# A change to a kernel

A Trainium2 kernel in raw Bass. Each change is traced through the code before it is run; then its result is given, and at the end why.

## The inputs

From the reference program:

~~~python
D_MODEL = 1024
BATCH = 1
SEQ = 512
DEPTH = 1
CHUNK = 64
GROUP_W = 512
N_GROUPS = 3
D_MIX = N_GROUPS * GROUP_W
H_A = 4
DH_A = GROUP_W // H_A
CONV_K = 4
POOL_WINDOWS = (2, 4, 8, 16)
N_POOL = len(POOL_WINDOWS)
DC_B = GROUP_W // N_POOL
H_C = 4
DH_C = GROUP_W // H_C
N_MEM = 256
EPS = 1e-6
_SIZES = (2 * GROUP_W, GROUP_W, GROUP_W, GROUP_W, 2 * H_A, GROUP_W, GROUP_W, GROUP_W, GROUP_W)
N_IN = sum(_SIZES)
_OFFS = tuple(int(v) for v in np.cumsum(_SIZES)[:-1])
SG_CHUNK = 128
SG_WIDTH = D_MODEL
SG_GROUPS = 8
SG_GROUP_DIM = SG_WIDTH // SG_GROUPS
GLA_HEADS = 4
GLA_KEY_DIM = D_MODEL // 2
GLA_VAL_DIM = D_MODEL
GLA_HEAD_K = GLA_KEY_DIM // GLA_HEADS
GLA_HEAD_V = GLA_VAL_DIM // GLA_HEADS
GLA_GATE_RANK = 16
GLA_GATE_TEMP = 16.0
GLA_CHUNK = 64
D_FF = 4 * D_MODEL
LN_EPS = 1e-5
DEEPNORM_ALPHA = (2.0 * DEPTH) ** 0.25
DEEPNORM_BETA = (8.0 * DEPTH) ** -0.25
D_IN = sum(SPLITS)
SPLIT_POINTS = [int(s) for s in np.cumsum(SPLITS)[:-1]]
def setup_inputs(seed=0):
    out = dict(first_inputs(seed))
    for name, value in second_inputs(seed + 1).items():
        if name != "x":
            out[name + "_2"] = value
    return out
def setup_inputs(seed=0):
    import zlib
    import numpy as np
    out = dict(_drawn_inputs(seed))
    spreads = {}
    factors = {'conv_b': 8.0,
     'mem_norm_g': 8.0,
     'b_in_2': 6.169,
     'sg_ln_g_2': 53.465,
     'sg_ln_b_2': 200.0,
     'sg_b_s_2': 6.223,
     'gla_w_gate2_2': 3.219,
     'gla_b_gate_2': 7.963,
     'gla_norm_g_2': 6.806,
     'ln1_b_2': 2.818,
     'ln2_b_2': 2.738,
     'pool_scale': 2.736,
     'mlstm_norm_g': 2.744}
    for name, (base, spread) in spreads.items():
        noise = np.random.default_rng([zlib.crc32(name.encode()), seed]).standard_normal(out[name].shape)
        drawn = base * np.exp(spread * noise) if base else spread * noise
        out[name] = __import__('jax').numpy.asarray(drawn.astype(out[name].dtype))
    for name, factor in factors.items():
        out[name] = (out[name] * factor).astype(out[name].dtype)
    return out
~~~

## The kernel

This version passes the check below. Parts that the changes do not touch are left out, as marked.

~~~python
import numpy as np
P = 128
S = 512
D = 1024
TT = S // P
KC = D // P
NMEM = 256
MT = NMEM // P
H = 4
GW = 512
RMS_EPS = 1e-6
LN_EPS = 1e-5
SCALE = float(P) ** -0.5
ALPHA = 2.0 ** 0.25
TEMP = 16
THIN = 16
STACK = 6 * THIN
# ... lines 18 to 20 left out
K1 = 1024
DV = 256
WARM_UP = 18
PAD = 8
# ... lines 25 to 27 left out
M1, M5, M6, M4, M3, M7, M2 = range(7)
# ... lines 29 to 36 left out
LN2_ORDER = (2, 3, 0, 1)
# ... lines 38 to 41 left out
def block_list(a):
# ... lines 43 to 67 left out
    low = 5 * D
    fm("q2", w_in2, 2 * D, D // 2)
    fm("k2", w_in2, 2 * D + D // 2, D // 2)
    tm("a_v", w_in2, D, D, (0, 1))
    fm("a_u", w_in2, 0, D)
    fm("g_a", w_in2, low + 16, D)
    fm("r", w_in2, 4 * D, D)
    fm("g_b", w_in2, low + 16 + D, D)
    fm("ff1", w_ff1, 0, 256)
    return blocks
def two_blocks(nc, a, out, x1_spill, m_spill, s_spill):
# ... lines 79 to 89 left out
    for n, (_, name, _) in enumerate(blocks):
# ... lines 91 to 96 left out
    def at(name, shape, offset, dt=f32):
        return nc.alloc_sbuf_tensor_at(name, shape, dt, offset=offset)
    def place(name, shape, dt=f32, size=4):
        n = int(np.prod(shape[1:])) * size
        t = at(name, shape, top[0], dt)
        top[0] += (n + 31) // 32 * 32
        return t
    RAW = [place(f"w_raw{i}", [P, 2048]) for i in range(2)]
    WH = [place(f"w_hi{i}", [P, 2048], f32r) for i in range(2)]
    WL = [place(f"w_lo{i}", [P, 2048], f32r) for i in range(2)]
    XS = top[0]
    top[0] += 32 * K1
    TURNED = top[0]
    TH = place("act_t_hi", [P, KC, S], f32r)
    TL = place("act_t_lo", [P, KC, S], f32r)
    A = top[0]
    top[0] += 88 * K1 + 64
    IDENT = place("ident", [P, P])
    TRIU = place("triu", [P, P])
    ONES = place("ones", [P, P])
    ROWS = place("reversed_rows", [P, 1], mybir.dt.uint32)
    VC = place("vector_columns_sb", [P, P + 2 + H + 2 * KC])
    THIN_RAW = place("thin_w_raw", [P, KC, THIN])
# ... lines 120 to 122 left out
    PINV = place("pool_edge", [P, 4, 16])
    NHALF = place("minus_half", [P, H])
    SSQ = place("mean_squares", [P, 16])
    RST = place("rstd", [P, 16])
    RTMP = place("rstd_tmp", [P, H])
    G8 = place("gates", [P, TT, 2 * H])
    LF = place("log_f", [P, TT, H])
    GT1 = place("gate_tmp", [P, TT, H])
    GG = place("i_minus_F", [P, TT, H])
    FS = place("F", [P, TT, H])
    FLOOR = place("den_floor", [P, TT, H])
    RDEN_PLACE = top[0]
    RDEN = place("den", [P, TT])
    NMR = at("minus_mean_times_rstd", [P, TT], RDEN_PLACE)
    SMX_PLACE = top[0]
    SMX = place("neg_max", [P, H])
    LNE = at("ln_epsilon", [P, 1], SMX_PLACE)
# ... lines 140 to 145 stand in the diff
    WL.append(at("w_lo2", [P, 2048], A + 48 * K1, f32r))
    WH.append(at("w_hi3_first", [P, 2048], TURNED, f32r))
    WL.append(at("w_lo3_first", [P, 2048], TURNED + 8 * K1, f32r))
# ... lines 149 to 153 left out
    MEM = at("mem", [P, MT, D], A + 32 * K1)
# ... lines 155 to 168 left out
    EE = at("decay", [P, H * S], XS)
# ... lines 170 to 172 left out
    QEC = at("q_decayed_right_halves", [P, H * S // 2], XS + 8 * K1)
    KE = at("k_decayed", [P, H * S], XS + 16 * K1)
    KEP = at("k_decayed_left_halves", [P, H * S // 2], XS + 16 * K1)
# ... lines 176 to 180 left out
    QKL = at("decayed_products", [P, H * S // 2], XS + 16 * K1)
# ... lines 182 to 184 left out
    SC = at("gla_scores", [P, H * TT, P], XS + 24 * K1)
    SCL = at("gla_scores_lo", [P, H, TT, P], XS + 24 * K1, f32r)
    RES = at("residual", [P, TT, D], A)
    XN = at("x_normed", [P, TT, D], A + 16 * K1)
    Y = at("y", [P, 12, S], A + 16 * K1)
# ... lines 190 to 200 left out
    XR = [[at(f"x_t_raw{u}{m}", [P, KC, 256], o + 8 * K1 * m) for m in range(2)] for u, o in enumerate((A + 16 * K1, A))]
    VOR = [at(f"w_vo_sums{i}", [P, 2048], o) for i, o in
           enumerate((A + 80 * K1 + 64, A + 32 * K1, A + 56 * K1, A + 64 * K1))]
    YOR = [at(f"w_out_sums{i}", [P, 2048], o) for i, o in enumerate((A + 56 * K1, A + 72 * K1))]
    VM_RAW = at("w_raw_vm0", [P, 2048], A + 64 * K1 + 64)
    VO0 = [at(f"w_vo_first_{s}", [P, 2048], XS + 8 * K1 * i, f32r) for i, s in enumerate(("hi", "lo"))]
    VOH, VOL = ([at(f"x_t_sum{i}_{s}", [P, 4, 256], o, f32r) for i, o in enumerate(places)]
                for s, places in (("hi", (XS, XS + 8 * K1, A + 76 * K1, A + 80 * K1)),
                                  ("lo", (XS + 4 * K1, XS + 12 * K1, XS + 12 * K1, A + 84 * K1))))
    FG = at("final_g_all", [P, D], A + 80 * K1 + 64)
    WG2 = at("w_gate2_repeated", [STACK, S], A + 84 * K1 + 64)
    PROB = [at(f"probs{i}", [P, H, NMEM], A + 56 * K1 + 4 * K1 * i) for i in range(2)]
    UP = at("u_padded", [P, 4, PAD + S], A + 40 * K1)
    PW = [at(f"pool_sum{i}", [P, PAD + S], A + 49 * K1 + 2560 * i) for i in range(2)]
    POOLW = at("pool_w_sb", [P, 4, P], A + 64 * K1)
    POOLWL = at("pool_w_lo", [P, 4, P], A + 64 * K1, f32r)
    POOLWH = at("pool_w_hi", [P, 4, P], A + 66 * K1, f32r)
# ... lines 218 to 223 stand in the diff
    K2 = at("k2", [P, H * S], A + 24 * K1)
    CUM = at("cum", [P, H * S], A + 32 * K1)
    V2 = at("v2", [P, TT, D], A + 40 * K1)
    V2H = at("v2_hi", [P, TT, D], A + 16 * K1, f32r)
    V2L = at("v2_lo", [P, TT, D], A + 40 * K1, f32r)
    SCH = at("gla_scores_hi", [P, H, TT, P], A + 32 * K1, f32r)
    VH = at("v_hat", [P, TT, D], A + 56 * K1)
    R = at("r_silu", [P, KC, S], A + 56 * K1)
    BV = at("b_v_all", [P, D], A + 72 * K1)
    WST = at("w_s_t", [P, 8, P], A + 72 * K1)
    BAV = at("b_av_all", [P, D], A + 76 * K1)
    BS = at("b_s_all", [P, 8, P], A + 76 * K1)
    ALT = at("a_low_t_hi_lo_hi", [STACK, S], A + 86 * K1 + 64, f32r)
    WG2S = at("w_gate2_hi_hi_lo", [STACK, S], A + 32 * K1, f32r)
    SGG = at("sg_g_all", [P, D], A + 80 * K1)
    SGB = at("sg_b_all", [P, D], A + 84 * K1)
    STATE = at("gla_state", [P, H, 256], A + 80 * K1)
    OJ = at("gla_o", [P, D], A + 84 * K1)
    L1G = at("ln1_g_all", [P, D], A + 72 * K1)
# ... lines 243 to 248 left out
    OLEFT = (XS, TURNED, TURNED + 8 * K1, TURNED + 16 * K1, XS + 24 * K1, A + 24 * K1)
    OLH, OLL = ([at(f"m_left{i}_{s}", [P, 4, 256], o + d, f32r) for i, o in enumerate(OLEFT)] for s, d in (("hi", 0), ("lo", 4 * K1)))
    OSUM = at("m_sum", [P, 4, 256], TURNED + 24 * K1)
# ... lines 252 to 257 left out
    UPH = [at(f"w_ff1_hi{i}", [P, 4, 256], o, f32r) for i, o in
           enumerate((base + 16 * K1, base + 20 * K1, base + 24 * K1, base + 28 * K1, A + 80 * K1))]
    UPL = [at(f"w_ff1_lo{i}", [P, 4, 256], o, f32r) for i, o in
           enumerate((base + 32 * K1, base + 36 * K1, base + 40 * K1, base + 44 * K1, A + 84 * K1))]
    S2 = at("hidden_sum_2", [P, QUADS, 4, 256], XS + 16 * K1)
    L2G = at("ln2_g_all", [P, D], XS + 16 * K1)
    L2B = at("ln2_b_all", [P, D], XS + 20 * K1)
    MH = [WH[0], at("w_hi3", [P, 2048], XS, f32r), WH[1]]
    ML_ = [WL[0], at("w_lo3", [P, 2048], XS + 8 * K1, f32r), WL[1]]
    MRAW = [at("w_raw2", [P, 2048], TURNED), RAW[0], RAW[1], at("w_raw3", [P, 2048], TURNED + 8 * K1)]
    MX = [TURNED + 16 * K1, A + 80 * K1, TURNED + 24 * K1, XS + 24 * K1]
    MXH = [at(f"hidden_hi{i}", [P, 4, 256], o, f32r)[:, :, :] for i, o in enumerate(MX)]
    MXL = [at(f"hidden_lo{i}", [P, 4, 256], o + 4 * K1, f32r)[:, :, :] for i, o in enumerate(MX)]
# ... lines 271 to 275 left out
    C_NORM, C_MEMN, C_CW, C_CB, C_MN, C_PS = 0, 8, 16, 48, 56, 60
# ... lines 277 to 281 left out
    with ctx:
        bank = [ctx.enter_context(nc.psum_tensor(f"bank{b}", [P, 512], f32)) for b in range(8)]
        def sem(name):
            return ctx.enter_context(nc.semaphore(name))
# ... lines 286 to 301 left out
        x_hi, x_lo = sem("x_hi_done"), sem("x_lo_done")
        bank_full = [sem(f"bank_full{b}") for b in range(8)]
        bank_free = [sem(f"bank_free{b}") for b in range(8)]
# ... lines 305 to 311 stand in the diff
                                                        ("poolw", "bv", "ws_and_bs", "sg", "w_vm0", "ln"))
        m_spilled, x1_spilled, x1_back, stored = (sem(s) for s in ("m_spilled", "x1_spilled", "x1_back", "stored"))
        ones_set, zeros_set, masks_set = (sem(s) for s in ("ones_set", "zeros_set", "masks_set"))
        squared, rstd_done = sem("squares_summed"), sem("rstd_done")
# ... lines 316 to 323 left out
        pooled, yb_done, x1_done = sem("pooled"), sem("yb_done"), sem("x1_done")
        lg_min, lg_softplus = sem("logit_min"), sem("logit_softplus")
# ... lines 326 to 333 stand in the diff
        vo_sum, vo_left_hi, vo_left_lo = (sem("x_t_sums" + s) for s in ("", "_hi", "_lo"))
# ... lines 335 to 340 stand in the diff
        turn, uses, block_done = {}, [0] * 8, {}
        def full(eng, key):
            b, u = turn[key]
            eng.wait_ge(bank_full[b], u + 1)
            return bank[b]
        def free(ins, key):
            ins.then_inc(bank_free[turn[key][0]], 1)
        def drained(eng, key):
            b, u = turn[key]
            eng.wait_ge(bank_free[b], u + 1)
# ... lines 351 to 366 left out
        WO_LEFT = (M1, M2, M5, "m0", "m1", M3, M6, M7, M4)
# ... lines 368 to 380 left out
        VO_AFTER = {GATES: (M1,), GATES + 1: (M2, M5), GATES + 2: (M3, M6), GATES + 3: (M7, M4),
# ... lines 382 to 393 left out
        def left_of(i, s):
            if i == M6:
                return S2[:, s, :, :]
            m, k = {M1: (0, 0), M5: (1, 0), M4: (1, 1), M3: (0, 0), M7: (1, 1), M2: (0, 1)}[i]
# ... lines 398 to 400 left out
        vo_w = [w.rearrange("(k c p) (n f) -> k n p c f", p=P, k=2, n=2)
                for w in (a["w_in"][0][:, 2 * GW:4 * GW], a["w_in_2"][0][:, 3 * D:4 * D])]
# ... lines 403 to 499 left out
        def _(pe):
# ... lines 501 to 533 left out
            def vo_product(i, between=None):
# ... lines 535 to 542 left out
                if m == M2: pe.wait_ge(vo_copied, 8 * u + 6)
# ... lines 544 to 707 left out
            def mlstm_sums(h):
                for b in (2, 3, 4):
                    drained(pe, ("ms", h, b))
                if h == 0:
                    for i in (M2, M7, M4):
# ... lines 713 to 761 left out
            def gate_logits():
                drained(pe, "thin_low")
                pe.wait_ge(gate2_lo, 1)
                for h in range(H):
                    dst = take(4 + h, ("lg", h))
                    give(pe.matmul(dst[:, :], WG2S[:, tile_of(h)], ALT[:, :], start=True, stop=True), ("lg", h))
# ... lines 768 to 772 left out
            def gla_pairs(level, half):
# ... lines 774 to 780 left out
                dst = take(6 + half, ("lv", level, half))
                for i in range(TT):
                    c = (half * TT + i) * P
# ... lines 784 to 790 stand in the diff
                if j == 0:
                    for h in range(H):
                        drained(pe, ("kdT", h))
                    pe.wait_ge(qcum_done, 1)
# ... lines 795 to 828 left out
            def turn_row(name, done, j):
                pe.wait_ge(done, j + 1)
                for i in range(2):
                    turn_four(lambda c: RES[:, j, tile_of(4 * i + c)], (2 if name == "x1T" else 6) + i, (name, j, i))
# ... lines 833 to 856 left out
            def w_out_products():
# ... lines 858 to 863 left out
                wo_done[M2] = wo_product(1, block_w[WO + 1], 2, onto=(vo_copied, 7))
# ... lines 865 to 1062 left out
        def _(act):
            links = [0]
            def link(ins):
                links[0] += 1
                ins.then_inc(act_chain, 1)
                act.wait_ge(act_chain, links[0])
# ... lines 1069 to 1107 left out
            def vo_first_copies():
                act.wait_ge(vo_first, 2)
                for t in range(2):
                    b = bank[VO_BANK[M1] + t]
                    act.activation(V[:, 2 + t, :, 0:P], quarters(b[:, :]), ACT.Copy).then_inc(vo_copied, 1)
                    act.activation(O[:, t, :], b[:, :], ACT.Copy, scale=-1.0).then_inc(vo_copied, 1)
                    act.activation(O[:, 2 + t, :], b[:, :], ACT.Copy, scale=-1.0).then_inc(vo_copied, 1)
# ... lines 1115 to 1140 left out
            def mean_squares(dst, src, c, before=0):
                if before:
                    act.wait_ge(squared, before)
                act.activation(dst, src, ACT.Square, scale=1 / 32, accum_out=SSQ[:, c:c + 1]).then_inc(squared, 1)
            def gates_softplus():
# ... lines 1146 to 1148 left out
                act.activation(GT1[:, :, :], GT1[:, :, :], ACT.Ln, bias=1.0).then_inc(softplus_done, 1)
            def mem_values_scaled():
                for j in range(MT):
                    drained(act, ("tm", first["vm"], j))
                    act.wait_ge(rstd_done, TT + j + 1)
                    act.activation(VM[:, j, :], VM[:, j, :], ACT.Copy, scale=RST[:, j:j + 1]).then_inc(vm_scaled, 1)
            def den_floor():
                drained(act, "m_columns")
                act.activation(FLOOR[:, :, :], FLOOR[:, :, :], ACT.Exp, scale=-1.0).then_inc(floor_done, 1)
# ... lines 1158 to 1162 left out
            def mlstm_exp(h):
                act.wait_ge(ml_arg, h + 1)
                act.activation(PP[h % 2][:, :], PP[h % 2][:, :], ACT.Exp, scale=-1.0).then_inc(ml_exp, 1)
            def softmax_exp(j):
                act.wait_ge(max_done, j + 1)
                for h in range(H):
                    b = full(act, ("cs", j, h // 2))
                    ins = act.activation(PROB[j % 2][:, h, :], b[:, (h % 2) * NMEM:(h % 2 + 1) * NMEM], ACT.Exp,
                                         bias=SMX[:, h:h + 1], scale=SCALE, accum_out=SSUM[:, h:h + 1])
# ... lines 1172 to 1180 left out
            def logits_softplus():
                for f, kw in ((ACT.Abs, None), (ACT.Exp, {"scale": -1.0}), (ACT.Ln, {"bias": 1.0})):
                    for h in range(H):
# ... lines 1184 to 1186 left out
                        ins = act.activation(b[:, :], b[:, :], f, **(kw or {"bias": col(C_GATE2 + h)}))
                        if f == ACT.Ln:
                            ins.then_inc(lg_softplus, 1)
                    if f != ACT.Ln:
                        link(ins)
# ... lines 1192 to 1198 left out
            def level_exp(l):
                act.wait_ge(lv_arg, 2 * (l + 1))
                act.activation(EE[:, :], EE[:, :], ACT.Exp, scale=1 / TEMP).then_inc(lv_exp, 1)
# ... lines 1202 to 1204 left out
            def squares_o(j):
                if j:
                    full(act, ("oT", j - 1, 1))
                for h in range(H):
                    b = full(act, ("o2", j, h // 2))
                    act.activation(OJ[:, h * DV:h * DV + DV], b[:, (h % 2) * DV:(h % 2 + 1) * DV], ACT.Square,
                                   scale=1 / 16, accum_out=SSQ[:, 10 + h:11 + h]).then_inc(squared, 1)
# ... lines 1212 to 1215 left out
            def x_chunks_hi(n):
                for c in TURN_X[n]:
                    b = full(act, ("xT", c))
                    act.activation(TH[:, c, :], b[:, :], ACT.Copy, scale=col(C_NORM + c)).then_inc(t_hi, 1)
            def side(n):
                if n in (1, 2):
                    for j in (2 * n - 2, 2 * n - 1):
                        act.wait_ge(x_in[j], 16)
                        mean_squares(XN[:, j, :], RES[:, j, :], MT + j)
                if n in (2, first["u"]):
                    i = 0 if n == 2 else 1
                    act.wait_ge(thin_in, 16 * (i + 1))
                    w = THIN_W[i][:, :, :, 0:THIN]
# ... lines 1229 to 1235 stand in the diff
                    link(act.activation(q, q, ACT.Copy, scale=SCALE))
                if n == GATES:
# ... lines 1238 to 1271 left out
                if n == LV + 2 * LEVELS - 5:
                    for half in range(2): last_level_hi(half)
# ... lines 1274 to 1286 stand in the diff
                    for h in range(H):
                        b = full(act, ("kdT", h))
                        act.activation(KDTH[:, h, :, :], quarters(b[:, :]), ACT.Copy).then_inc(split_hi, 1)
# ... lines 1290 to 1305 left out
            def drain(n):
# ... lines 1307 to 1316 left out
                if name in ("q", "k"):
                    c0 = 4 if name == "k" else 0
                    for key, c in fm:
                        b = full(act, key)
                        act.activation(QK[:, c0 + c, :], b[:, :], ACT.Identity, bias=col(C_CB + c0 + c),
                                       scale=col(C_CW + 24 + c0 + c)).then_inc(conv_first, 1)
# ... lines 1323 to 1326 left out
                to = {"u": lambda c: UP[:, c, PAD:PAD + S], "z_a": lambda c: Y[:, c, :],
                      "z_b": lambda c: Y[:, 4 + c, :], "z_c": lambda c: Y[:, 8 + c, :]}.get(name)
                if to:
                    if n == ML:
                        act.wait_ge(vo_left_lo, len(VO_LEFT))
                    for key, c in fm:
                        b = full(act, key)
                        free(act.activation(to(c), b[:, :], ACT.Silu if name[0] == "z" else ACT.Copy), key)
                        if name == "u" and c == 2: pooled_hi(1)
                        if name == "z_b" and c == 0: pooled_hi(3)
                if name in ("q2", "k2"):
                    for key, c in fm:
                        b = full(act, key)
                        if name == "q2":
                            ins = act.activation(Q2[:, c * S:c * S + S], b[:, :], ACT.Identity, bias=col(C_B2 + 16 + c), scale=SCALE)
                        else:
                            ins = act.activation(K2[:, c * S:c * S + S], b[:, :], ACT.Identity, bias=col(C_B2 + 20 + c))
# ... lines 1344 to 1349 left out
                if name in ("a_u", "g_a", "r", "g_b"):
                    for key, c in fm:
                        b = full(act, key)
                        if name == "a_u":
                            free(act.activation(U[:, c, :], b[:, :], ACT.Gelu_apprx_tanh, bias=col(C_B2 + c)), key)
                        if name == "g_a":
                            act.activation(b[:, :], b[:, :], ACT.Sigmoid, bias=col(C_B2G + c)).then_inc(ga_sig, 1)
# ... lines 1357 to 1360 left out
                        if name == "g_b":
                            act.activation(b[:, :], b[:, :], ACT.Sigmoid, bias=col(C_B2G + 8 + c)).then_inc(gb_sig, 1)
# ... lines 1363 to 1389 left out
            def w_out2_operands():
# ... lines 1391 to 1402 left out
                act.activation(WL[4][:, :], WH[4][:, :].bitcast(f32), ACT.Copy, scale=-1.0).then_inc(w2_hi, 1)
# ... lines 1404 to 1407 left out
                act.activation(W2L[:, :], W2H[:, :].bitcast(f32), ACT.Copy, scale=-1.0).then_inc(w2_hi, 1)
# ... lines 1409 to 1417 left out
            def h1_normed(j):
                act.wait_ge(centered, j + 1)
                act.activation(RES[:, j, :], RES[:, j, :], ACT.Identity, bias=NMR[:, j:j + 1],
                               scale=RST[:, j:j + 1]).then_inc(h1_done, 1)
# ... lines 1422 to 1485 left out
            def mem_chunks_hi(c0, c1, s):
                act.wait_ge(memt_in[s], 16)
                for c in range(c0, c1):
                    act.activation(MEMH[:, c, :], MEMT[:, c, :], ACT.Copy, scale=col(C_MEMN + c)).then_inc(t_hi, 1)
# ... lines 1490 to 1536 left out
            def right_hi(p):
                i, s = divmod(p, QUADS)
                if i in (M1, M3, M2):
                    act.wait_ge(quad_raw[s], 16 * (VO_LOADS[s] + 1 + (M1, M3, M2).index(i)))
# ... lines 1541 to 1570 left out
            def square_sum(q, r):
                act.wait_ge(ff1_relu, 3 * (q - 1) + r + 1)
                f = ff1_quadrant(q, *((0, 0), (1, 1), (0, 1))[r])
                act.activation(f, f, ACT.Square).then_inc(f1_done, 1)
            def square_last(q):
                act.wait_ge(last_relu, q)
                f = ff1_quadrant(q, 1, 0)
                act.activation(f, f, ACT.Square).then_inc(f1_done, 1)
# ... lines 1579 to 1614 left out
            square_sum(PAIRS - 1, 2)
            for p in range(2, PRODUCTS):
# ... lines 1617 to 1625 stand in the diff
            def link(ins):
                links[0] += 1
                ins.then_inc(dve_chain, 1)
                dve.wait_ge(dve_chain, links[0])
# ... lines 1630 to 1819 left out
            def mlstm_out(h):
# ... lines 1821 to 1842 left out
                dve.wait_ge(rstd_done, MT + TT + h + 1)
# ... lines 1844 to 1942 left out
            def products(h):
# ... lines 1944 to 1953 left out
                dve.tensor_tensor(QKP[:, :], Q2[:, c], K2[:, c], ALU.mult).then_inc(lv_qk, 1)
# ... lines 1955 to 1957 left out
            def last_level_products():
                half, left, right, view = level_views(LEVELS - 1)
                dve.wait_ge(lv_exp, LEVELS)
                to = [t[:, :].rearrange("p (b t) -> p b t", t=half) for t in (QEC, QKL)]
                dve.tensor_tensor(to[0], view(Q2)[:, :, right], view(EE)[:, :, right], ALU.mult).then_inc(lv_qk, 1)
                dve.tensor_tensor(to[1], view(K2)[:, :, left], view(EE)[:, :, left], ALU.mult).then_inc(lv_qk, 1)
# ... lines 1964 to 1971 left out
            def level_operands(l):
# ... lines 1973 to 1978 left out
                dve.tensor_tensor(QEC[:, :].rearrange("p (b t) -> p b t", t=half), view(Q2)[:, :, right], view(EE)[:, :, right],
                                  ALU.mult).then_inc(lv_qk, 1)
                keys, decays = (t[:, :].rearrange("p (c r b t) -> p r c b t", r=2, b=P // (2 * half), t=2 * half)[:, :, :, :, left]
                                for t in (K2, EE))
                to = KEP[:, :].rearrange("p (c b t) -> p c b t", b=P // (2 * half), t=2 * half)
                dve.tensor_tensor(to[:, :, :, left], keys[:, 0], decays[:, 0], ALU.mult).then_inc(lv_qk, 1)
                dve.tensor_tensor(to[:, :, ::-1, 2 * half - 1:half - 1:-1], keys[:, 1], decays[:, 1], ALU.mult).then_inc(lv_qk, 1)
            def diagonal_merge(h):
# ... lines 1987 to 1991 left out
                to = SC[:, h * TT:h * TT + TT, :].rearrange("p (c r) t -> p c (r t)", r=2)
                free(dve.copy_predicated(to, mask, b[:, :].rearrange("p (c t) -> p c t", c=TT // 2)), ("lv", -1, h))
            def level_merge(l, pair):
# ... lines 1995 to 2005 left out
                to = tiles.rearrange("p c t -> p (c t)").rearrange("p (c b t) -> p c b t", c=TT, t=2 * half)[:, :, :, right]
                mask = MASK[:, l, :].rearrange("p (b t) -> p b t", t=2 * half)[:, :, right]
# ... lines 2008 to 2014 stand in the diff
                cum = CUM[:, :].rearrange("p (c t) -> p c t", t=P)
# ... lines 2016 to 2023 stand in the diff
                dve.wait_ge(chunk_hi, 2 * j + 2)
                lower(SCL[:, :, j, :], scores_of(j), SCH[:, :, j, :]).then_inc(chunk_lo, 1)
# ... lines 2026 to 2031 left out
            def gla_norm(j):
                dve.wait_ge(rstd_done, MT + TT + H + TT + TT + j + 1)
                for i in range(2):
                    b = full(dve, ("o2", j, i))
                    free(dve.tensor_tensor(OJ[:, 512 * i:512 * i + 512].rearrange("p (a b) -> p a b", a=2),
                                           b[:, :].rearrange("p (a b) -> p a b", a=2),
# ... lines 2038 to 2044 stand in the diff
                        if j == 0:
                            ins = dve.tensor_copy(STATE[:, h, :], src)
                        else:
# ... lines 2048 to 2068 left out
            def half_stats(src, j, i):
                return dve.bn_stats(BN[:, j, i, :], src[:, j, 512 * i:512 * i + 512])
            def mean_var(j):
                return dve.bn_aggr(MV[:, j, :], BN[:, j, :, :].rearrange("p a b -> p (a b)"))
            def v_norm(j):
                dve.wait_ge(av_gelu, TT + j + 1)
                half_stats(VH, j, 0)
                link(half_stats(VH, j, 1))
                mean_var(j).then_inc(ln_var, 1)
                dve.wait_ge(sg_in, 32)
                dve.wait_ge(ln_var, j + 1)
                dve.scalar_tensor_tensor(VH[:, j, :], VH[:, j, :], MV[:, j, 0:1], SGG[:, :], ALU.subtract,
                                         ALU.mult).then_inc(v_centered, 1)
                dve.wait_ge(v_centered, j + 1)
                dve.wait_ge(rstd_done, MT + TT + H + TT + j + 1)
                dve.scalar_tensor_tensor(VH[:, j, :], VH[:, j, :], RST[:, j:j + 1], SGB[:, :], ALU.mult,
# ... lines 2085 to 2091 left out
            def sg_gate(i):
                if i == 0:
                    dve.wait_ge(ws_in, 32)
                for g in (2 * i, 2 * i + 1):
                    drained(dve, fm_key("a_u", g))
                    b = full(dve, ("sg", g))
                    link(dve.tensor_tensor(quarters(b[:, :]), quarters(b[:, :]),
# ... lines 2099 to 2105 left out
            def side(n):
                if n in (1, 2):
                    for j in (2 * n - 2, 2 * n - 1):
                        dve.wait_ge(rstd_done, j + 1)
                        dve.tensor_scalar(XN[:, j, :], RES[:, j, :], RST[:, MT + j:MT + j + 1], None, ALU.mult).then_inc(x_normed, 1)
# ... lines 2111 to 2115 left out
                if n == GATES:
                    x_t_raw(0, 1)
                    x_t_raw(0, 0)
                    b, r = full(dve, "thin_gates"), slice(0, 2 * THIN)
# ... lines 2120 to 2129 stand in the diff
                if n == GATES + 1:
                    dve.wait_ge(ident_in, 16)
                    for j in range(MT):
                        dve.wait_ge(rstd_done, TT + j + 1)
                        dve.tensor_scalar(MROWS[:, j, :], IDENT[:, :], RST[:, j:j + 1], None, ALU.mult).then_inc(mem_diagonals, 1)
# ... lines 2135 to 2219 left out
            def row_stats(j, half):
                if j >= 2 and half == 1: dve.wait_ge(vo_added, WO2_ADDS + WO2_PART[P7] + j - 1)
                ins = half_stats(RES, j, half)
                if half == (1 if j < 2 else 0):
                    link(ins)
                    mean_var(j).then_inc(ln_var, 1)
            def h1_times_g(j):
                if j == 0: dve.wait_ge(ln_in, 16)
                full(dve, ("h1T", j, 1))
                dve.tensor_tensor(RES[:, j, :], RES[:, j, :], L1G[:, :], ALU.mult).then_inc(h1_done, 1)
# ... lines 2230 to 2414 left out
            def x1_scale(j):
                dve.wait_ge(fg_wg2_in, 16 * (1 + STACK // THIN))
                dve.wait_ge(rstd_done, MT + TT + H + j + 1)
                r = RES[:, j, :]
                dve.scalar_tensor_tensor(r, r, RST[:, 6 + j:7 + j], FG[:, :], ALU.mult, ALU.mult).then_inc(x1_done, 1)
# ... lines 2420 to 2503 left out
            def squares(m):
# ... lines 2505 to 2548 left out
            def rows(m, n, t):
                return RES[:, 2 * m + t, 512 * n:512 * n + 512]
            def fold(i, t, *quadrants):
                key = ("ff2", i, t)
                b = full(dve, key)
                for m, n, op in quadrants:
                    ins = dve.tensor_tensor(rows(m, n, t), rows(m, n, t), b[:, :], op)
                free(ins, key)
                drained(dve, key)
            def fold_one(t):
                key = ("ff2", M1, t)
# ... lines 2560 to 2565 left out
            def last_stats(j, n):
                link(half_stats(RES, j, n))
                mean_var(j).then_inc(ln_var, 1)
            def last_norm(j, parts=1):
# ... lines 2570 to 2583 stand in the diff
            up_lo_of(1)
            left_sum_lo(SAL[2][:, :, :], turned(H1T, 1, 1), SAH[2][:, :, :], 1)
            up_sums(2)
# ... lines 2587 to 2594 left out
            for g in range(FF1_PRODUCTS):
# ... lines 2596 to 2604 left out
                if g == 6: squares(0)
                if g == 8: squares(1)
# ... lines 2607 to 2613 left out
            for p in range(2, PRODUCTS):
# ... lines 2615 to 2623 left out
                if i == M6 and s >= 2:
                    sum_four(s)
                    fold(M5, s - 2, (1, 1, ALU.add))
                if i == M4 and s >= 2: fold(M6, s - 2, (0, 1, ALU.add))
                if i == M4 and s >= 2: sum_three(s - 2)
                if i == M3 and s < 2: sum_three(s + 2)
                if i == M3 and s >= 2: fold(M4, s - 2, (1, 0, ALU.add))
                if i == M7 and s >= 2:
                    fold(M3, s - 2, (0, 1, ALU.add))
                    half_stats(RES, s - 2, 1)
            for t in range(2):
                fold(M7, t, (1, 0, ALU.subtract), (1, 1, ALU.add))
                half_stats(RES, 2 + t, 0)
# ... lines 2637 to 2646 stand in the diff
            def link(ins):
                links[0] += 1
                ins.then_inc(pool_chain, 1)
                pool.wait_ge(pool_chain, links[0])
            def rstd(dst, src, w, mean, eps):
                if roots[0]:
                    pool.wait_ge(rstd_done, roots[0])
                roots[0] += 1
                link(pool.tensor_scalar(RTMP[:, 0:w], src, mean, eps, ALU.mult, ALU.add))
                pool.tensor_tensor(dst, RTMP[:, 0:w], NHALF[:, 0:w], ALU.pow).then_inc(rstd_done, 1)
# ... lines 2657 to 2660 left out
            link(pool.memset(NHALF[:, :], -0.5))
            for i, c in enumerate((2, 3, 4, 5, 0, 1)):
                pool.wait_ge(squared, i + 1)
                rstd(RST[:, c:c + 1], SSQ[:, c:c + 1], 1, 1.0, RMS_EPS)
# ... lines 2665 to 2677 left out
            for h in range(H):
                pool.wait_ge(ml_ss, h + 1)
                rstd(RST[:, 10:14], SSQ[:, 10:14], 4, 1 / P, RMS_EPS)
# ... lines 2681 to 2693 left out
            load_all(BV[:, :], a["b_in_2"][0, 3 * D:4 * D], bv_in)
            for j in range(TT):
                pool.wait_ge(squared, MT + TT + j + 1)
                rstd(RST[:, 6 + j:7 + j], SSQ[:, 6 + j:7 + j], 1, 1.0, RMS_EPS)
            pool.wait_ge(x1_done, TT)
            pool.dma_start(x1_spill.rearrange("(j p) n -> p j n", p=P), RES[:, :, :]).then_inc(x1_spilled, 16)
            pool.memset(LNE[:, :], LN_EPS).then_inc(ones_set, 1)
# ... lines 2701 to 2707 left out
            load_all(BAV[:, :], a["b_in_2"][0, D:2 * D], bv_in)
# ... lines 2709 to 2716 left out
            for j in range(TT):
                pool.wait_ge(ln_var, j + 1)
                rstd(RST[:, j:j + 1], MV[:, j, 1:2], 1, 1.0, LN_EPS)
# ... lines 2720 to 2737 left out
            pool.dma_start(RES[:, :, :], x1_spill.rearrange("(j p) n -> p j n", p=P)).then_inc(x1_back, 16)
# ... lines 2739 to 2743 left out
            for j in range(TT):
# ... lines 2745 to 2747 left out
                pool.wait_ge(ln_var, TT + j + 1)
                rstd(RST[:, j:j + 1], MV[:, j, 1:2], 1, 1.0, LN_EPS)
                pool.wait_ge(rstd_done, roots[0])
                pool.tensor_scalar(NMR[:, j:j + 1], MV[:, j, 0:1], RST[:, j:j + 1], -1.0, ALU.mult, ALU.mult).then_inc(centered, 1)
            for j in range(TT):
                pool.wait_ge(h1_done, TT + j + 1)
                pool.dma_start(RES[:, j, :], a["ln1_b_2"][0].partition_broadcast(P), accum_op=ALU.add).then_inc(ln_in, 16)
# ... lines 2755 to 2768 left out
        def _(sp):
# ... lines 2770 to 2780 left out
            def load_x(j):
                sp.dma_start(RES[:, j, :], a["x"][0, j * P:j * P + P, :]).then_inc(x_in[j], 16)
# ... lines 2783 to 2811 left out
            sp.wait_ge(vo_lo, vo_count(M2))
            sp.dma_start(four_chunks(VOR[1]), vo_w[0][1, 1]).then_inc(quad_raw[1], 16)
            for n in range(GATES + 3, ff1_0):
                if n == WO + 2:
# ... lines 2816 to 2819 left out
                    for i in range(STACK // THIN):
                        sp.dma_start(WG2[THIN * i:THIN * (i + 1), :], a["gla_w_gate2_2"][0]).then_inc(fg_wg2_in, 16)
# ... lines 2822 to 2876 left out
            for i, j in enumerate(LN2_ORDER[:-1]):
                sp.wait_ge(h2_done, i + 1)
                sp.dma_start(out[0, j * P:j * P + P, :], RES[:, j, :]).then_inc(stored, 16)
            j = LN2_ORDER[-1]
            for i in range(2):
                sp.wait_ge(h2_done, TT + i)
                h = slice(i * D // 2, (i + 1) * D // 2)
                sp.dma_start(out[0, j * P:j * P + P, h], RES[:, j, h]).then_inc(stored, 16)
# ... lines 2885 to 2923 left out
~~~

## The check

Each version is built for the chip and then run in the instruction-level simulator with its race detector on. The run must end, and the outputs must be finite and agree with the reference within bounds. A version can fail by a data race, a semaphore race, a deadlock, NaN or inf, wrong values, a read of memory that it has not written, or a refusal by the build. The simulator fills memory that was never written with NaN and refuses most reads of bytes that still belong to an earlier tile.

## Change 1, to the kernel above

~~~diff
--- before.py
+++ after.py
@@ -140,6 +140,7 @@
     SSUM = place("row_sum", [P, H])
     BN = place("bn", [P, TT, 2, 6])
     MV = place("mean_var", [P, TT, 2])
+    LH = place("last_half_moments", [P, 8])
     ETOT = place("exp_total", [P, H * TT])
     assert top[0] <= 229344, top[0]
     WH.append(at("w_hi2", [P, 2048], A + 40 * K1, f32r))
@@ -218,6 +219,8 @@
     UPD = at("pooled_hi", [P, 4, S], XS + 24 * K1, f32r)
     UPDL = at("pooled_lo", [P, 4, PAD + S], A + 40 * K1, f32r)
     SINK = at("squares_sink", [P, D], A + 68 * K1)
+    SINK_LAST = at("last_squares_sink", [P, 512], TURNED)
+    CENTRED = at("last_tile_centred", [P, D], TURNED + 4 * K1)
     U = at("u_gelu", [P, KC, S], A)
     WSR = at("w_s_by_source", [P, 8, P], A)
     Q2 = at("q2", [P, H * S], A + 16 * K1)
@@ -305,7 +308,7 @@
         ident_in, columns_in, tables_in, thin_in, fg_wg2_in = (
             sem(s + "_in") for s in ("ident", "columns", "tables_and_masks", "thin", "fg_and_wg2"))
         thin_hi, thin_lo = sem("thin_hi"), sem("thin_lo")
-        gate2_hi, gate2_lo, low_hi = sem("w_gate2_hi"), sem("w_gate2_lo"), sem("a_low_hi")
+        low_hi, gate2_lo = sem("w_gate2_then_a_low_hi"), sem("w_gate2_lo")
         mem_in, mb_in = [sem(f"mem_in{j}") for j in range(MT)], sem("m_all_in")
         x_in = [sem(f"x_in{j}") for j in range(TT)]
         poolw_in, bv_in, ws_in, sg_in, vm0_loaded, ln_in = (sem(s + "_in") for s in
@@ -326,8 +329,7 @@
         lv_arg, lv_exp, lv_qk = sem("level_arg"), sem("level_exp"), sem("level_operands")
         av_gelu, v_centered, vhat_done, ga_sig, gb_sig = (sem(s) for s in
                                                           ("av_gelu", "v_centered", "vhat_done", "ga_sigmoid", "gb_sigmoid"))
-        qc_exp, qcum_done, kd_arg, kd_exp, kd_done, etot_done = (sem("gla_" + s) for s in
-                                                                ("qcum_exp", "qcum", "kdec_arg", "kdec_exp", "kdec", "exp_total"))
+        gla_exps, qcum_done, kd_arg = (sem("gla_" + s) for s in ("total_queries_keys_exp", "qcum", "kd_arg_then_done"))
         split_hi, chunk_hi, chunk_lo = sem("q_c_probs_t_pooled_and_kdec_t_hi"), sem("gla_chunk_hi"), sem("gla_chunk_lo")
         m_ready = sem("m_ready")
         vo_hi, vo_lo = (sem("w_vo_" + s) for s in ("hi", "lo"))
@@ -335,6 +337,7 @@
         xr_done = sem("x_t_raw_done")
         vo_first, vo_copied, vo_added, o_done = (sem("vo_" + s) for s in ("first_product", "first_copied", "part_added", "o_sigmoid"))
         centered = sem("ln_centered")
+        last_moments, last_shift, last_squares = (sem("last_tile_" + s) for s in ("half_moments", "shift", "squares"))
         ln_var, h1_done, h2_done, f1_done = sem("ln_var"), sem("h1_done"), sem("h2_done"), sem("f1_done")
         pool_chain, dve_chain, act_chain = sem("pool_chain"), sem("dve_chain"), sem("act_chain")
         block = ctx.enter_context(nc.Block())
@@ -784,7 +787,7 @@
                     last = pe.matmul(dst[:, tile_of(i)], KEP[:, c:c + P], QEC[:, c:c + P], start=True, stop=True)
                 give(last, ("lv", level, half))
             def kdec_turn():
-                pe.wait_ge(kd_done, 1)
+                pe.wait_ge(kd_arg, 2)
                 for h in range(H):
                     turn_four(lambda j: KE[:, h * S + j * P:h * S + j * P + P], 2 + h, ("kdT", h))
             def gla_out(j):
@@ -1229,7 +1232,7 @@
                     act.activation(w, THIN_RAW[:, :, :].unsqueeze(2).to_broadcast(w.shape), ACT.Copy).then_inc(thin_hi, 1)
                 if n == LOW:
                     act.wait_ge(fg_wg2_in, 16 * (1 + STACK // THIN))
-                    act.activation(WG2S[:, :], WG2[:, :], ACT.Copy).then_inc(gate2_hi, 1)
+                    act.activation(WG2S[:, :], WG2[:, :], ACT.Copy).then_inc(low_hi, 1)
                     b = full(act, "thin_low")
                     act.activation(ALT[:, :], b[0:STACK, :], ACT.Identity, bias=VC[0:STACK, C_LOW:C_LOW + 1]).then_inc(low_hi, 1)
                     q = VC[:, C_B2 + 16:C_B2 + 20]
@@ -1274,13 +1277,13 @@
                 if n == GO - 3:
                     act.wait_ge(lv_qk, LAST_LEVEL + 6)
                     act.activation(ETOT[:, :], CUM[:, :].rearrange("p (c t) -> p c t", t=P)[:, :, P - 1], ACT.Exp,
-                                   scale=1 / TEMP).then_inc(etot_done, 1)
-                    act.activation(EE[:, :], CUM[:, :], ACT.Exp, scale=1 / TEMP).then_inc(qc_exp, 1)
+                                   scale=1 / TEMP).then_inc(gla_exps, 1)
+                    act.activation(EE[:, :], CUM[:, :], ACT.Exp, scale=1 / TEMP).then_inc(gla_exps, 1)
                 if n == GO - 2:
                     act.wait_ge(kd_arg, 1)
-                    act.activation(EE[:, :], EE[:, :], ACT.Exp, scale=1 / TEMP).then_inc(kd_exp, 1)
+                    act.activation(EE[:, :], EE[:, :], ACT.Exp, scale=1 / TEMP).then_inc(gla_exps, 1)
                 if n == GO - 1:
-                    act.wait_ge(kd_done, 1)
+                    act.wait_ge(kd_arg, 2)
                     chunk_split(0)
                     act.wait_ge(x1_spilled, 16 * 3)
                     chunk_split(1)
@@ -1617,9 +1620,19 @@
                 left_hi(p)
                 right_hi(p)
             act.wait_ge(ones_set, 3)
-            for i, j in enumerate(LN2_ORDER):
+            def last_root(j):
+                act.wait_ge(last_moments, 1)
+                drained(act, ("ff2", M2, 1))
+                act.activation(SINK_LAST[:, :], RES[:, j, 0:512], ACT.Square, bias=LH[:, 2:3], accum_out=LH[:, 6:7]).then_inc(last_squares, 1)
+                link(act.activation(LH[:, 4:5], LH[:, 5:6], ACT.Square, scale=1 / D, bias=LH[:, 3:4]))
+                act.activation(LH[:, 4:5], LH[:, 4:5], ACT.Identity, scale=-1.0, bias=LH[:, 1:2]).then_inc(last_shift, 1)
+                act.wait_ge(last_shift, 1)
+                act.wait_ge(last_squares, 1)
+                act.activation(RST[:, j:j + 1], LH[:, 6:7], ACT.Sqrt, scale=1 / D, bias=LH[:, 4:5]).then_inc(rstd_done, 1)
+            for i, j in enumerate(LN2_ORDER[:-1]):
                 act.wait_ge(ln_var, 2 * TT + i + 1)
                 act.activation(RST[:, j:j + 1], MV[:, j, 1:2], ACT.Sqrt, bias=LNE[:, :]).then_inc(rstd_done, 1)
+            last_root(LN2_ORDER[-1])
         @block.vector
         def _(dve):
             links = [0]
@@ -2008,7 +2021,7 @@
                 free(dve.copy_predicated(to, mask.unsqueeze(1).to_broadcast([P, TT, 2 * nb, half]),
                                          b[:, :].rearrange("p (c b t) -> p c b t", c=TT, t=half)), ("lv", l, pair))
             def q_cum():
-                dve.wait_ge(qc_exp, 1)
+                dve.wait_ge(gla_exps, 2)
                 dve.tensor_tensor(QE[:, :], Q2[:, :], EE[:, :], ALU.mult).then_inc(qcum_done, 1)
             def k_dec_arg():
                 dve.wait_ge(qcum_done, 1)
@@ -2016,8 +2029,8 @@
                 dve.tensor_tensor(EE[:, :].rearrange("p (c t) -> p c t", t=P), cum[:, :, P - 1:P].to_broadcast([P, H * TT, P]),
                                   cum, ALU.subtract).then_inc(kd_arg, 1)
             def k_dec():
-                dve.wait_ge(kd_exp, 1)
-                dve.tensor_tensor(KE[:, :], K2[:, :], EE[:, :], ALU.mult).then_inc(kd_done, 1)
+                dve.wait_ge(gla_exps, 3)
+                dve.tensor_tensor(KE[:, :], K2[:, :], EE[:, :], ALU.mult).then_inc(kd_arg, 1)
             def chunk_split(j):
                 dve.wait_ge(chunk_hi, 2 * j + 1)
                 lower(V2L[:, j, :], V2[:, j, :], V2H[:, j, :]).then_inc(chunk_lo, 1)
@@ -2038,7 +2051,7 @@
                                            RST[:, 10 + 2 * i:12 + 2 * i].unsqueeze(2).to_broadcast([P, 2, DV]),
                                            ALU.mult), ("o2", j, i))
                 if j < TT - 1:
-                    dve.wait_ge(etot_done, 1)
+                    dve.wait_ge(gla_exps, 1)
                     for h in range(H):
                         b = full(dve, ("kv", j, h // 2))
                         src = b[:, (h % 2) * DV:(h % 2 + 1) * DV]
@@ -2120,10 +2133,10 @@
                     free(dve.tensor_scalar(GATES_T[:, :], b[r, :], VC[r, C_BG:C_BG + 1], None, ALU.add), "thin_gates")
                 if n == LOW:
                     r = slice(4 * THIN, 6 * THIN)
-                    dve.wait_ge(gate2_hi, 1)
+                    dve.wait_ge(low_hi, 1)
                     lower(WG2S[r, :], WG2[r, :], WG2S[r, :]).then_inc(gate2_lo, 1)
                     b, r = full(dve, "thin_low"), slice(2 * THIN, 4 * THIN)
-                    dve.wait_ge(low_hi, 1)
+                    dve.wait_ge(low_hi, 2)
                     free(dve.scalar_tensor_tensor(ALT[r, :], b[r, :], VC[r, C_LOW:C_LOW + 1], ALT[r, :].bitcast(f32),
                                                   ALU.add, ALU.subtract), "thin_low")
                     x_t_raw(1, 1)
@@ -2570,14 +2583,15 @@
                 r = LN2_ORDER.index(j)
                 dve.wait_ge(ln_in, 16 * (3 + TT))
                 dve.wait_ge(ln_var, 2 * TT + r + 1)
-                dve.scalar_tensor_tensor(RES[:, j, :], RES[:, j, :], MV[:, j, 0:1], L2G[:, :], ALU.subtract,
+                to = CENTRED[:, :] if j == LN2_ORDER[-1] else RES[:, j, :]
+                dve.scalar_tensor_tensor(to, RES[:, j, :], MV[:, j, 0:1], L2G[:, :], ALU.subtract,
                                          ALU.mult).then_inc(centered, 1)
                 dve.wait_ge(centered, TT + r + 1)
                 dve.wait_ge(rstd_done, MT + TT + H + 4 * TT + r + 1)
                 link(dve.reciprocal(RST[:, j:j + 1], RST[:, j:j + 1]))
                 for i in range(parts):
                     h = slice(i * D // parts, (i + 1) * D // parts)
-                    dve.scalar_tensor_tensor(RES[:, j, h], RES[:, j, h], RST[:, j:j + 1], L2B[:, h], ALU.mult,
+                    dve.scalar_tensor_tensor(RES[:, j, h], to[:, h], RST[:, j:j + 1], L2B[:, h], ALU.mult,
                                              ALU.add).then_inc(h2_done, 1)
             up_sums(1)
             left_sums()
@@ -2637,10 +2651,26 @@
                 last_stats(2 + t, 1)
             last_norm(2)
             last_norm(3)
-            for t in range(2):
-                fold(M2, t, (0, 0, ALU.add))
-                last_stats(t, 0)
-                last_norm(t, t + 1)
+            def last_half_moments(j):
+                link(dve.bn_aggr(LH[:, 0:2], BN[:, j, 1, :]))
+                dve.tensor_scalar(LH[:, 1:2], LH[:, 1:2], 0.5, LN_EPS, ALU.mult, ALU.add)
+                dve.tensor_scalar(LH[:, 3:4], LH[:, 0:1], -0.5, None, ALU.mult)
+                dve.tensor_scalar(LH[:, 7:8], LH[:, 0:1], 0.5, None, ALU.mult)
+                dve.tensor_scalar(LH[:, 2:3], LH[:, 0:1], -1.0, None, ALU.mult).then_inc(last_moments, 1)
+                dve.wait_ge(last_moments, 1)
+            def last_fold(j):
+                key = ("ff2", M2, 1)
+                b = full(dve, key)
+                r = RES[:, j, 0:512]
+                free(dve.scalar_tensor_tensor(r, r, 1.0, b[:, :], ALU.mult, ALU.add, accum_out=LH[:, 5:6]), key)
+                drained(dve, key)
+                dve.tensor_scalar(MV[:, j, 0:1], LH[:, 5:6], 1 / D, LH[:, 7:8], ALU.mult, ALU.add).then_inc(ln_var, 1)
+            fold(M2, 0, (0, 0, ALU.add))
+            last_stats(0, 0)
+            last_norm(0)
+            last_half_moments(1)
+            last_fold(1)
+            last_norm(1, 2)
         @block.gpsimd
         def _(pool):
             links, roots = [0], [0]
~~~

### Trace

1. Hunks in order.
- LH, [P, 8] f32, 32 bytes, is placed before ETOT.
- SINK_LAST (2 KiB at TURNED) and CENTRED (4 KiB at TURNED + 4 KiB) are added.
- gate2_hi folds into low_hi.
- qc_exp, etot_done and kd_exp become gla_exps; kd_done joins kd_arg.
- Three last_* semaphores are added.
- PE kdec_turn waits kd_arg 2.
- ACT: WG2S increments low_hi, the three exps increment gla_exps, GO - 1 waits kd_arg 2, and last_root replaces the fourth root.
- DVE: q_cum, k_dec, gla_norm and LOW get new counts.
- last_norm goes through CENTRED for tile 1; the tail gets last_half_moments and last_fold.

2. Space and semaphores. LH adds exactly 32 bytes under `assert top[0] <= 229344`; left-out placements keep the total from being formed. Five semaphores go from the two merges (gate2_hi, qc_exp, etot_done, kd_exp, kd_done), one name gla_exps arrives, and three last_* arrive, so the net is -1.

3. Can low_hi >= 1 be met by the wrong increment? ACT issues the WG2S copy (to 1), then ALT (to 2). The Trainium skill's PSUM page calls the ScalarE queue strict FIFO, and both increments come from that one engine. DVE waits 1 before `lower(WG2S...)` and 2 before reading ALT. PE gate_logits waits drained("thin_low") and gate2_lo, both behind those DVE instructions. Counts agree.

4. gla_exps: ETOT gives 1, the query exp into EE gives 2, the key exp gives 3. gla_norm needs ETOT and waits 1; q_cum needs EE and waits 2; k_dec waits 3. The third increment cannot precede kd_arg 1, which follows qcum_done, which follows gla_exps 2. kd_arg: k_dec_arg gives 1, k_dec gives 2, both DVE. ACT at GO - 2 waits 1, while at GO - 1 PE needs KE, and PE and ACT wait 2. The chain ACT 2, DVE 1, ACT 3, DVE 2, PE has no cycle.

5. Is the tile-1 right half final when last_half_moments reads BN[:, 1, 1, :]? It is written at M7, s = 3, by `half_stats(RES, s - 2, 1)`, after fold(M3, 1, (0, 1)). Later folds: M7 touches m = 1, tiles 2 and 3; M2 touches (0, 0). So RES[:, 1, 512:1024] stays put. Several linked DVE instructions lie between the statistics and bn_aggr. The aggregate of one six-value record gives LH0 = m1, LH1 = v1.

6. DVE moments. link waits for bn_aggr, then LH1 = 0.5 v1 + eps, LH3 = -0.5 m1, LH7 = 0.5 m1, LH2 = -m1 with last_moments. None of the four reads another's result. DVE waits the last increment, and the earlier three precede it on the same FIFO, as with the two half_stats before one link in v_norm.

7. last_fold(1). full waits bank_full for ("ff2", M2, 1); r = RES[:, 1, 0:512], which is rows(0, 0, 1), becomes r + bank. That equals the old fold. accum_out puts the sum of the new half in LH5. One PSUM input and one SBUF input is legal for VectorE. Is LH5 read stale? `drained(dve, key)` waits the instruction's own increment before the tensor_scalar. Does accum_out need a prior value? The Trainium skill's VectorE page describes such an op as the main instruction plus an accumulator read that writes the destination, so LH5 has a writer before its first read. MV mean = LH5/1024 + 0.5 m1, the full mean.

8. Arithmetic of the root. LH6 = sum over the left half of (x - m1)^2. LH4 first = (LH5/1024 - 0.5 m1)^2 = (m - m1)^2. LH4 then = 0.5 v1 + eps - (m - m1)^2. The root's argument, LH6/1024 + LH4, is E(x - m1)^2 - (m - m1)^2 + eps, since the right half contributes 512 v1 / 1024 = 0.5 v1. It is variance plus eps, so no LNE bias is missing; last_norm takes the reciprocal as before. The argument is positive beyond rounding for a spread-out row.

9. ACT order in last_root. last_moments 1 orders LH1, LH2 and LH3; drained orders LH5 and RES. The Square into LH4 is linked before the Identity reads it. last_shift and last_squares are waited before Sqrt reads LH4 and LH6. Each intermediate is behind a completion wait.

10. Could DVE overwrite RES[:, 1, 0:512] while ACT squares it? The old first STT wrote RES in place, which would overlap. The new one has `to = CENTRED[:, :]`. DVE first writes RES after `rstd_done >= MT + TT + H + 4*TT + 4`, which is ACT's final increment, itself after last_squares 1. The question closes there.

11. Who else uses TURNED to TURNED + 8 KiB? m_left1 hi/lo and w_raw2 live there, and TH and w_hi3_first before. DVE writes CENTRED after bank_full of ("ff2", M2, 1). That is the last product folded, so earlier PE reads of these operands have completed in program order. ACT and DVE conversions from w_raw2 feed PE, so they are earlier still. ACT writes SINK_LAST after DVE's bank_free, later than DVE's own reads. The sink ends at TURNED + 2 KiB, below CENTRED. The PE schedule itself is left out; the fold order printed puts M2, tile 1 last. CENTRED is written whole (1024 columns) and waited through centered TT + 4 before its halves are read.

12. Tail counts. ln_var: tiles 2, 3, 0 give 9, 10, 11, and last_fold gives 12, which last_norm(1) waits. ACT's loop waits 9, 10, 11. rstd_done still gains four. h2_done: 1, 2, 3, then 4 and 5; SP waits 1, 2, 3, then 4, 5. DVE's wait for ACT comes after last_moments and bank_free are given, so no cycle forms. The key is in turn because PE's block is traced before ACT's.

13. Weighing: merged counters keep one incrementing engine each, the variance identity holds, and no operand is illegal by the printed rules. The riskiest new access is ACT's square of RES beside DVE's normalisation, closed by `to = CENTRED[:, :]` with the rstd_done wait; next is the reuse of TURNED, closed by bank_full of M2, tile 1. The forecast is a pass, with small doubt from the unseen space total and PE lines.

Verdict before the run: it passes the check (chance of passing: 88 in 100).

### Result

The version passed the check. It also gave the right result on a Trainium2 chip.

## Why change 1 passed

A near version failed with a data race:

~~~text
RaceCondition: Single-core race (core 0)
WRITE(residual_136) without proper synchronization with prior op READ(residual_136) which is Activation instruction #577, but this WRITE is only synchronized with Activation instructions through #576.
Prior Instruction I-7884 : ACT Activation wait:S[bank_free3]>=35 out=[dt.float32@last_squares_sink_185_set:[[512, 128], [1, 512]], dt.float32@last_half_moments_83_set+6:[[8, 128], [1, 1]]] in=[dt.float32@residual_136_set+1024:[[4096, 128], [1, 512]], dt.float32@last_half_moments_83_set+2:[[8, 128], [1, 1]], 1, 0] func=ActivationFunctionType.Square  update:S[last_tile_squares]++1
[cut]
~~~

From that version to this one:

~~~diff
--- before.py
+++ after.py
@@ -221,4 +221,5 @@
     SINK = at("squares_sink", [P, D], A + 68 * K1)
     SINK_LAST = at("last_squares_sink", [P, 512], TURNED)
+    CENTRED = at("last_tile_centred", [P, D], TURNED + 4 * K1)
     U = at("u_gelu", [P, KC, S], A)
     WSR = at("w_s_by_source", [P, 8, P], A)
@@ -2583,5 +2584,6 @@
                 dve.wait_ge(ln_in, 16 * (3 + TT))
                 dve.wait_ge(ln_var, 2 * TT + r + 1)
-                dve.scalar_tensor_tensor(RES[:, j, :], RES[:, j, :], MV[:, j, 0:1], L2G[:, :], ALU.subtract,
+                to = CENTRED[:, :] if j == LN2_ORDER[-1] else RES[:, j, :]
+                dve.scalar_tensor_tensor(to, RES[:, j, :], MV[:, j, 0:1], L2G[:, :], ALU.subtract,
                                          ALU.mult).then_inc(centered, 1)
                 dve.wait_ge(centered, TT + r + 1)
@@ -2590,5 +2592,5 @@
                 for i in range(parts):
                     h = slice(i * D // parts, (i + 1) * D // parts)
-                    dve.scalar_tensor_tensor(RES[:, j, h], RES[:, j, h], RST[:, j:j + 1], L2B[:, h], ALU.mult,
+                    dve.scalar_tensor_tensor(RES[:, j, h], to[:, h], RST[:, j:j + 1], L2B[:, h], ALU.mult,
                                              ALU.add).then_inc(h2_done, 1)
             up_sums(1)
~~~

The weak place is the read of tile 1's left half on ScalarE. `last_root` squares `RES[:, j, 0:512]` as soon as the bank is drained, while VectorE moves on to `last_norm(1, 2)`. The first `scalar_tensor_tensor` there waits only on `ln_in` and `ln_var`, and the `ln_var` increment comes from VectorE itself. Nothing orders it after ScalarE's Square.

In the near version that instruction wrote `RES[:, j, :]` in place. The message gives the prior read as the Square into `last_squares_sink`, reading `residual_136_set+1024` (tile 1, columns 0 to 511). The write is synchronized only through Activation #576, while the read is #577. The writing instruction is not named. It must be this one: the later writes to this half of `RES` stand behind the `rstd_done` wait, the fold's write comes before the `bank_free` wait of the Square, and the repair moves only this write.

This version sends the product to `CENTRED`, so both engines only read `RES`. The first overwrite follows `rstd_done >= MT + TT + H + 4 * TT + 4`, which ScalarE's Sqrt gives only after `act.wait_ge(last_squares, 1)`.

The rule is in the skill's architecture page: engines run in parallel and synchronize only through semaphores. `CENTRED` at `TURNED + 4 * K1` also misses the 2 KiB sink at `TURNED`.

The trace in hindsight. The forecast was right. Step 10 decided it: it named the in-place write, the overlap with the Square, `to = CENTRED[:, :]` and the `rstd_done` wait, which is the near version's fault. Step 2 is false in "from the two merges": there are three (into `low_hi`, `gla_exps` and `kd_arg`). Its five names and the net of -1 recount correctly. Step 11 rested on left-out PE lines for M2, tile 1 being last, and step 2 left the space total open. The build and the simulator pass settle the space total and find no race on `TURNED` in that run. The chip run gave the right result, so the variance identity of step 8 holds there too.

To carry over. When a statistic moves to a second engine that reads a tile directly, check whether the first engine's next in-place write to that tile waits for that read, and follow any new destination to the wait that guards its final write back.
